# A change to a kernel

A Trainium2 kernel in raw Bass. Each change is traced through the code before it is run; then its result is given, and at the end why.

## The inputs

From the reference program:

~~~python
D_MODEL = 1024
BATCH = 1
SEQ = 512
DEPTH = 1
CHUNK = 64
POOL_WIDTH = 512
POOL_WINDOWS = (2, 4, 8, 16)
POOL_GROUPS = len(POOL_WINDOWS)
POOL_GROUP_DIM = POOL_WIDTH // POOL_GROUPS
MLSTM_WIDTH = 1024
MLSTM_HEADS = 4
MLSTM_HEAD_DIM = MLSTM_WIDTH // MLSTM_HEADS
CONV_WIDTH = 4
N_BRANCHES = 2
SPLITS = (POOL_WIDTH,
          POOL_WIDTH + MLSTM_WIDTH,
          POOL_WIDTH + 2 * MLSTM_WIDTH,
          POOL_WIDTH + 3 * MLSTM_WIDTH,
          POOL_WIDTH + 3 * MLSTM_WIDTH + 2 * MLSTM_HEADS)
IN_COLS = SPLITS[-1] + N_BRANCHES * D_MODEL
N_EXPERTS = 32
TOP_K = 4
D_FF = D_MODEL
SWIGLU_ALPHA = 1.702
SWIGLU_LIMIT = 7.0
EXPERT_BLOCK = 128
LN_EPS = 1e-5
DEEPNORM_ALPHA = (2.0 * DEPTH) ** 0.25
DEEPNORM_BETA = (8.0 * DEPTH) ** -0.25
kernel_name = 'hybrid_pool_mlstm_moe_encoder'
~~~

The reference program's inputs, by name, type and shape:

~~~text
x: float32 [1, 512, 1024]
ln0_g: float32 [1024]
ln0_b: float32 [1024]
w_in: float32 [1, 1024, 5640]
conv_w: float32 [1, 4, 1024]
conv_b: float32 [1, 1024]
w_q: float32 [1, 4, 256, 256]
w_k: float32 [1, 4, 256, 256]
b_if: float32 [1, 8]
mh_gain: float32 [1, 1024]
w_pool: float32 [1, 4, 128, 128]
b_pool: float32 [1, 512]
ls_pool: float32 [1, 512]
w_branch_pool: float32 [1, 512, 1024]
w_branch_mlstm: float32 [1, 1024, 1024]
w_out: float32 [1, 1024, 1024]
ln1_g: float32 [1, 1024]
ln1_b: float32 [1, 1024]
w_router: float32 [1, 1024, 32]
b_router: float32 [1, 32]
w_e1: float32 [1, 32, 1024, 2048]
b_e1: float32 [1, 32, 2048]
w_e2: float32 [1, 32, 1024, 1024]
b_e2: float32 [1, 32, 1024]
ln2_g: float32 [1, 1024]
ln2_b: float32 [1, 1024]
~~~

## The kernel

This version passes the check below. Parts that the changes do not touch are left out, as marked.

~~~python
from contextlib import ExitStack
import concourse.bass as bass
from concourse import mybir
F32 = mybir.dt.float32
U32 = mybir.dt.uint32
I32 = mybir.dt.int32
ALU = mybir.AluOpType
ACT = mybir.ActivationFunctionType
X_AXIS = mybir.AxisListType.X
P = 128
BANK = 512
def build_program(nc, A, out):
    _, S, D = A["x"].shape
    NT = S // P
    KD = D // P
    _, TAPS, MW = A["conv_w"].shape
    _, H, DH, _ = A["w_q"].shape
    _, PG, PGD, _ = A["w_pool"].shape
    PW = PG * PGD
    _, _, E = A["w_router"].shape
    FF = A["w_e2"].shape[2]
    KF = FF // P
# ... lines 23 to 25 left out
    TOPK = 4
# ... lines 27 to 40 left out
    VW = DH + 1
    W_COLS = NT * S - P * NT * (NT - 1) // 2
    CAP = P
    ROUNDS = S // CAP
    N_ITER = ROUNDS * E
    NO_TOKEN = 1 << 20
    CG = 4
    TB = P // CG
    NB = CAP // TB
    HW_ = 2 * FF // CG
    YW = D // CG
# ... lines 52 to 56 left out
    x1_dram = nc.dram_tensor("x1_rows", (S, D), F32, kind="Internal").ap()
# ... lines 58 to 64 left out
    with ExitStack() as ctx:
        def sb(name, cols, dt=F32, parts=P):
            return ctx.enter_context(nc.sbuf_tensor(name, [parts, cols], dt))
        def sem(name):
            return ctx.enter_context(nc.semaphore(name))
# ... lines 70 to 72 left out
        W1_COLS, W2_COLS = KD * 2 * FF, KF * D
        XT_AT = D
        B1_AT = XT_AT + KD * CAP
        B2_AT = B1_AT + 2 * HW_
        HID_AT = B2_AT + 2 * YW
        HID_COLS = NB * HW_ // 2
        Y_AT = HID_AT + 5 * HID_COLS
        REST_COLS = max(Y_AT + NB * YW, RING * KD * PANEL + MC * S)
        big = sb("big", W1_COLS + W2_COLS + P)
        rest = sb("rest", REST_COLS)
        gate_area = sb("gate_area", KD * S)
        P1 = sb("P1", NT * S)
        hn = sb("hn", NT * DH)
        ident = sb("ident", P)
        tri = sb("tri", P)
        tri_strict = sb("tri_strict", P)
        ones = sb("ones", BANK)
# ... lines 90 to 97 left out
        stat = sb("stat", 96)
# ... lines 99 to 108 left out
        itern = sb("itern", TOPK * NT)
        slot_id = sb("slot_id", TOPK * NT)
        slot = sb("slot", NB, U32)
        quarter = sb("quarter", 1)
# ... lines 113 to 118 stand in the diff
            for s in shape:
                n *= s
            v = t[:, at:at + n]
            if len(shape) == 2:
                return v.rearrange("p (a b) -> p a b", a=shape[0])
            if len(shape) == 3:
                return v.rearrange("p (a b c) -> p a b c", a=shape[0], b=shape[1])
# ... lines 126 to 139 stand in the diff
        h0T = cut(big, 0, KD, S)
        uT = cut(big, U_AT, MC, UST)
        hnT = uT
        v_sb = cut(big, V_AT, NT, H, VW)
        mixT = cut(big, MIX_AT, PG, S)
        pT = cut(big, P_AT, PG, PST)
        P0 = cut(big, P_AT, NT, S)
        pool_w = cut(big, Q_AT, PG, S)
        qT = cut(big, Q_AT, EC, S)
        kT = cut(big, K_AT, EC, S)
        wqk = cut(big, QK_AT, 2 * H, EC, DH)
        wtmp = cut(big, TMP_AT, W_COLS)
        wout = cut(big, P_AT, KD, D)
        sig = cut(big, TMP_AT, 2, 2 * BANK)
        sig_o = [gate_area[:, MERGE_ROWS * P:MERGE_ROWS * P + S], big[:, SIG_O_AT:SIG_O_AT + S]]
        ring = cut(rest, 0, RING, KD, PANEL)
        last_v = cut(rest, (H - 1) * KD * PANEL, KD, PANEL + 2 * H)
        GAIN_ROW = 64
        gain_col, bias_col = (chan[:, GAIN_ROW + KD * n:GAIN_ROW + KD * (n + 1)] for n in range(2))
        if_tok = cut(if_rows, 0, NT, 2 * H)
# ... lines 160 to 166 stand in the diff
        tile_stats = cut(stat, 0, NT, 16)
        var_all, rstd_all, newton_all = (tile_stats[:, :, c:c + 1] for c in (13, 14, 15))
        XTAB_AT = 2
        SLOTS_AT = XTAB_AT + NB * N_ITER
# ... lines 171 to 177 stand in the diff
        spread = P1[:, SPREAD_AT:IOTA_AT]
        iota_row = P1[:, IOTA_AT:IOTA_AT + P]
        chosen = cut(P1, IOTA_AT + P, TOPK, E)
        place_oh = cut(gate_area, 0, NT * TOPK, P)
        iter_oh = cut(gate_area, NT * TOPK * P, NT * TOPK, P)
# ... lines 183 to 185 left out
        wpool = big[:, SIG_O_AT:SIG_O_AT + PG * PGD]
        onehot = hn[:, 0:TOPK * NT * E]
        logits, mask, chosen_rank, rank_tmp = (hn[:, NT * E * n:NT * E * (n + 1)] for n in range(TOPK, TOPK + 4))
        colv = cut(cols, 0, NT, 2 * H)
        wrv = cut(wr, 0, KD, E)
        SPARE_AT = Y_AT + NB * YW
        PAIRS, HOME = KD // 2, 1
        W2_UNITS = 2
# ... lines 194 to 200 stand in the diff
            if k // 2 < HOME:
                return W1[:, k, HW_ * g:HW_ * (g + 1)]
            at_col = 2 * FF * (k % 2) + HW_ * g
            for piece in spare[k // 2 - HOME]:
                if at_col < piece.shape[1]:
                    return piece[:, at_col:at_col + HW_]
# ... lines 207 to 213 stand in the diff
        first_xT = cut(rest, HID_AT + 4 * HID_COLS, KD, NB, TB)
        b1_raw = rest[:, B1_AT:B1_AT + HW_]
        b1_all = rest[:, B1_AT + HW_:B1_AT + 2 * HW_]
        b2_raw = rest[:, B2_AT:B2_AT + YW]
        b2_all = rest[:, B2_AT + YW:B2_AT + 2 * YW]
        gS = cut(rest, HID_AT, NB, HW_ // 2)
        lS = cut(rest, HID_AT + HID_COLS, NB, HW_ // 2)
        sS = cut(rest, HID_AT + 2 * HID_COLS, NB, HW_ // 2)
# ... lines 222 to 242 left out
        ps = ctx.enter_context(nc.psum_tensor("ps", [P, 8, BANK], F32))
# ... lines 244 to 278 left out
        gemm_out = sem("gemm_out")
# ... lines 280 to 292 left out
        hout_ready = sem("hout_ready")
        gate_done = sem("gate_done")
        gate_ready = sem("gate_ready")
        y_done = sem("y_done")
        merged_ready = sem("merged_ready")
        wo_done = sem("wo_done")
        wo_read = sem("wo_read")
# ... lines 300 to 303 left out
        logits_done = sem("logits_done")
        router_exp = sem("router_exp")
        dist_ready = sem("dist_ready")
        mask_ready = sem("mask_ready")
        rank_done = sem("rank_done")
        rank_read = sem("rank_read")
        pos_ready = sem("pos_ready")
# ... lines 311 to 316 stand in the diff
        spread_done = sem("spread_done")
        tables_ready = sem("tables_ready")
        bias_zeroed = sem("bias_zeroed")
# ... lines 320 to 322 left out
        xg_landed = sem("xg_landed")
        w1_landed = [sem(f"w1_landed{k}") for k in range(PAIRS)]
        spare_landed = [sem(f"spare_landed{k}") for k in range(PAIRS - HOME)]
        w2_landed = [sem(f"w2_landed{u}") for u in range(W2_UNITS)]
# ... lines 327 to 329 left out
        w2_used = sem("w2_used")
        x_tr = sem("x_tr")
        xT_ready = sem("xT_ready")
        xT_turned = sem("xT_turned")
        aT_turned = sem("aT_turned")
        xT_half = sem("xT_half")
# ... lines 336 to 381 left out
        S_AT = [(2, 0), (3, 0), (4, 0), (4, 256)]
# ... lines 383 to 389 left out
        def _(sp):
            def load_x(i):
                sp.dma_start(X0v[:, i, :], x_rows[P * i:P * (i + 1), :]).then_inc(x_landed[i], 16)
            load_x(0)
            for j, name in enumerate(("ln0_g", "ln0_b")):
                sp.dma_start(chan_rows[GAIN_ROW + KD * j:GAIN_ROW + KD * (j + 1), :], A[name].rearrange("(c p) -> c p", p=P)).then_inc(ln0_rows_landed, 16)
            for n, (_, c0, _) in enumerate(PANELS):
                if n >= RING:
                    sp.wait_ge(gemm_done, at[PANEL_LAST[n - RING]] + 1)
                if n == H - 1:
                    sp.dma_start(last_v[:, :, 0:PANEL], w_in_k[:, :, c0:c0 + PANEL]).then_inc(ring_landed[n], 16)
                    sp.dma_start(last_v[:, :, PANEL:PANEL + 2 * H], w_in_k[:, :, COL_IF:COL_IF + 2 * H]).then_inc(wif_landed, 16)
                else:
                    sp.dma_start(ring[:, n % RING], w_in_k[:, :, c0:c0 + PANEL]).then_inc(ring_landed[n % RING], 16)
                if n < NT - 1:
                    load_x(n + 1)
                if n == H - 1:
                    sp.dma_start(gain[:], A["ln0_g"].rearrange("(a d) -> a d", a=1).broadcast_to([P, D])).then_inc(ln_landed, 16)
                    sp.dma_start(bias[:], A["ln0_b"].rearrange("(a d) -> a d", a=1).broadcast_to([P, D])).then_inc(ln_landed, 16)
                if n == H - 1:
                    sp.dma_start(chan_rows[0:TAPS * MC, :], A["conv_w"][0].rearrange("t (c p) -> (t c) p", p=P)).then_inc(small_landed, 16)
                    r0 = TAPS * MC
                    for name, n in (("conv_b", MC), ("mh_gain", MC), ("b_pool", PG), ("ls_pool", PG)):
                        sp.dma_start(chan_rows[r0:r0 + n, :], A[name][0].rearrange("(c p) -> c p", p=P)).then_inc(small_landed, 16)
                        r0 += n
                    for j in range(2):
                        sp.dma_start(gate_b[F_AT * j:F_AT * j + H, j:j + 1], A["b_if"][0, H * j:H * (j + 1)].rearrange("(h a) -> h a", a=1)).then_inc(small_landed, 16)
                    sp.dma_start(wrv, A["w_router"][0].rearrange("(k p) e -> p k e", p=P)).then_inc(router_landed, 16)
                    sp.dma_start(br[:], A["b_router"][0:1, :].broadcast_to([P, E])).then_inc(router_landed, 16)
                if n == 5:
                    sp.wait_ge(h0_ready, NT)
                    sp.dma_start(gain[:], A["ln1_g"].broadcast_to([P, D])).then_inc(ln1_landed, 16)
                    sp.dma_start(bias[:], A["ln1_b"].broadcast_to([P, D])).then_inc(ln1_landed, 16)
                if n == 5:
                    sp.dma_start(cut(wpool, 0, PG, PGD), A["w_pool"][0].rearrange("g c d -> c g d")).then_inc(wpool_landed, 16)
                if n == 7:
                    for h in range(H):
                        for j, name in enumerate(("w_q", "w_k")):
                            sp.dma_start(wqk[:, 2 * h + j], A[name][0, h].rearrange("(c p) e -> p c e", p=P)).then_inc(wqk_landed, 16)
            w_bp = A["w_branch_pool"][0].rearrange("(k p) n -> p k n", p=P)
            w_bm = A["w_branch_mlstm"][0].rearrange("(k p) n -> p k n", p=P)
            for m in range(KD):
# ... lines 432 to 439 left out
                for k0, src in ((0, w_in_k[:, :, COL_G + P * m:COL_G + P * (m + 1)]),
                                (KD, w_in_k[:, :, COL_G + D + P * m:COL_G + D + P * (m + 1)]),
                                (2 * KD, w_bp[:, :, P * m:P * (m + 1)]),
                                (2 * KD + PG, w_bm[:, :, P * m:P * (m + 1)])):
                    nk = src.shape[1]
                    sp.dma_start(t[:, k0:k0 + nk, :], src).then_inc(merge_landed[s], 16)
                if m == 1:
                    sp.wait_ge(gemm_done, len(order))
                    sp.dma_start(wout, A["w_out"][0].rearrange("(k p) n -> p k n", p=P)).then_inc(wout_landed, 16)
            sp.wait_ge(merged_ready, KD)
            def first_rows(e):
# ... lines 451 to 486 stand in the diff
            n_it = sp.snap(sp.value_load(more_iter[0:1, 0:1], min_val=0, max_val=(ROUNDS - 1) * E) + E)
            with sp.Fori(1, n_it - 2) as it:
                load_w1(it + 1, sp.snap((it + 1) % E))
                load_w2(it, sp.snap(it % E))
            for k in range(PAIRS):
                if k == PAIRS // 2:
                    load_w2(n_it - 2, E - 2)
# ... lines 494 to 504 left out
            for i in range(NT):
                for n in range(D // BANK):
                    sp.wait_ge(out_ready, 2 * i + n + 1)
                    sp.dma_start(out_rows[P * i:P * (i + 1), BANK * n:BANK * (n + 1)], X0v[:, i, BANK * n:BANK * (n + 1)]).then_inc(out_stored, 16)
            sp.wait_ge(out_stored, 32 * NT)
        @block.gpsimd
        def _(pool):
            n_step = [0]
            def step(ins):
                n_step[0] += 1
                ins.then_inc(pool_step, 1)
                pool.wait_ge(pool_step, n_step[0])
# ... lines 517 to 519 left out
            nc.gpsimd.memset(ones[:], 1.0).then_inc(consts_made, 1)
            nc.gpsimd.memset(uT[:, :, 0:CPAD], 0.0).then_inc(pads_made, 1)
            nc.gpsimd.memset(pT[:, :, 0:PAD], 0.0).then_inc(pads_made, 1)
            nc.gpsimd.memset(v_sb[:, :, :, DH:VW], 1.0).then_inc(pads_made, 1)
# ... lines 524 to 539 left out
            nc.gpsimd.memset(stat[:, 67:68], 0.0).then_inc(consts_made, 1)
# ... lines 541 to 555 left out
                nc.gpsimd.tensor_tensor(pool_w[:, g, :], pool_w[:, g, :], pT[:, g, PAD:PST], ALU.subtract).then_inc(pooled_ready, 1)
            pool.wait_ge(pv_done, H * NT)
            step(nc.gpsimd.iota(iota_row, pattern=[[1, P]], base=0, channel_multiplier=0, allow_small_or_imprecise_dtypes=True))
            step(nc.gpsimd.memset(spread, 1.0))
# ... lines 560 to 579 stand in the diff
                pool.wait_ge(idx_ready, it)
                own_wait()
                for b in range(NB):
                    pool.indirect_dma_start(out=xq[:, b, :], out_offset=None, in_=x1_quarters,
                                            in_offset=bass.IndirectOffsetOnAxis(ap=idx[:, b:b + 1], axis=0),
                                            bounds_check=S * CG - 1, oob_is_err=False).then_inc(xg_landed, 16)
            def scatter(it):
                pool.wait_ge(y_ready, it + 1)
                own_wait()
                nc.gpsimd.tensor_copy(slot[:], slot_table[:, bass.ds(it * NB - NB, NB)]).then_inc(slot_ready, 1)
                pool.wait_ge(slot_ready, it)
                own_wait()
                for b in range(NB):
# ... lines 593 to 601 stand in the diff
            step(nc.gpsimd.memset(fourth, 1.0))
            step(nc.gpsimd.affine_select(out=fourth, in_=fourth, compare_op=ALU.is_ge, fill=0.0, base=0,
                                         pattern=[[-TOPK, TB]], channel_multiplier=1))
            step(nc.gpsimd.affine_select(out=fourth, in_=fourth, compare_op=ALU.is_ge, fill=0.0, base=TOPK - 1,
                                         pattern=[[TOPK, TB]], channel_multiplier=-1))
            step(nc.gpsimd.memset(no_rows, 0.0))
            nc.gpsimd.memset(last_gate, 0.0).then_inc(late_consts, 1)
            nc.gpsimd.tensor_copy(last_slot, slot_table[:, bass.ds(n_it * NB - NB, NB)]).then_inc(last_slots, 1)
            pool.wait_ge(last_slots, 1)
            own_wait()
            for b in range(NB):
                pool.indirect_dma_start(out=y_quarters, out_offset=bass.IndirectOffsetOnAxis(ap=last_slot[:, b:b + 1], axis=0),
                                        in_=no_rows, in_offset=None,
                                        bounds_check=S * TOPK * CG - 1, oob_is_err=False).then_inc(last_zeroed, 16)
# ... lines 616 to 621 left out
            pool.indirect_dma_start(out=last_gate, out_offset=None, in_=gate_of_row,
                                    in_offset=bass.IndirectOffsetOnAxis(ap=last_row, axis=0),
                                    bounds_check=S * TOPK - 1, oob_is_err=False).then_inc(last_gates, 16)
# ... lines 625 to 627 left out
        def _(act):
            n_step = [0]
            def step(ins):
                n_step[0] += 1
                ins.then_inc(act_step, 1)
                act.wait_ge(act_step, n_step[0])
            def rstd(n):
# ... lines 635 to 637 left out
                act.activation(stat[:, s0 + 14:s0 + 15], stat[:, s0 + 14:s0 + 15], ACT.Exp, scale=-0.5).then_inc(rstd_ready, 1)
# ... lines 639 to 652 left out
            def take_v(n):
                i, h = V_ORDER[n] % NT, V_ORDER[n] // NT
                if h == H - 1:
                    act.wait_ge(gemm_done, at[("v", V_ORDER[n])] + 1)
                    act.activation(if_tok[:, i, :], ps[:, n % 2, DH:DH + 2 * H], ACT.Copy).then_inc(if_out, 1)
# ... lines 658 to 660 left out
            act.activation(chan[:, GAIN_ROW:GAIN_ROW + 2 * KD], ps[:, 3, 0:2 * KD], ACT.Copy).then_inc(ln0_cols_ready, 1)
# ... lines 662 to 665 left out
            for i in range(NT):
# ... lines 667 to 671 left out
                else:
                    act.wait_ge(chan_tr, 1)
                    act.activation(chan[:, 0:CHANNEL_ROWS], ps[:, 3, 0:CHANNEL_ROWS], ACT.Copy).then_inc(chan_ready, 1)
# ... lines 675 to 707 left out
            act.wait_ge(pooled_ready, PG)
            act.wait_ge(mix_done, PG)
# ... lines 710 to 734 left out
            for i in range(NT):
                rstd(NORM1 + i)
                act.wait_ge(x1_ready, i + 1)
                act.dma_start(x1_dram[P * i:P * (i + 1), :], X0v[:, i, :]).then_inc(x1_stored, 16)
                act.wait_ge(x1_tr, i + 1)
# ... lines 740 to 745 stand in the diff
            n_it = act.snap(act.value_load(more_iter[0:1, 0:1], min_val=0, max_val=(ROUNDS - 1) * E) + E)
            def glu_sigmoid(it1):
                act.wait_ge(glu_ready, it1)
                act.activation(sS, gS, ACT.Sigmoid, scale=GLU_ALPHA).then_inc(sig_ready, 1)
            def load_b1(e):
                act.dma_start(b1_raw[0:P:TB, :],
                              A["b_e1"][0, bass.ds(e, 1), :].rearrange("a (g n) -> (a g) n", g=CG)).then_inc(b1_landed, 16)
# ... lines 753 to 760 stand in the diff
            act.wait_ge(b1_spread, 1)
            load_b1(1)
            glu_sigmoid(1)
            act.dma_start(gain[:], A["ln2_g"].broadcast_to([P, D])).then_inc(ln2_landed, 16)
            act.dma_start(bias[:], A["ln2_b"].broadcast_to([P, D])).then_inc(ln2_landed, 16)
# ... lines 766 to 769 left out
            act.activation(X0[:], X0[:], ACT.Copy, scale=DEEP_ALPHA).then_inc(x1_scaled, 1)
# ... lines 771 to 779 left out
            act.dma_start(main_rows.rearrange("p (j a) -> p j a", a=1),
                          main_dram.rearrange("(j t) (k a) -> (t k) j a", t=TB, a=1), allow_slow_non_contiguous=True).then_inc(main_landed, 16)
# ... lines 782 to 785 left out
            for g in range(2, CG):
                for b in range(NB):
                    act.activation(yL[TB * b:TB * (b + 1), g, :], yS[TB * g:TB * (g + 1), b, :], ACT.Copy).then_inc(late_moved, 1)
            act.preload_act_table_set("natural_log_exp_and_others")
            for i in range(NT):
# ... lines 791 to 793 left out
                act.activation(stat[:, s0 + 14:s0 + 15], stat[:, s0 + 14:s0 + 15], ACT.Exp, scale=-0.5).then_inc(rstd2_ready, 1)
        @block.vector
        def _(dve):
            n_step = [0]
            def step(ins):
                n_step[0] += 1
                ins.then_inc(dve_step, 1)
                dve.wait_ge(dve_step, n_step[0])
# ... lines 802 to 805 left out
            def close_statistics(n, pieces):
                s0 = 16 * (n % 4)
                step(nc.vector.bn_aggr(stat[:, s0 + 12:s0 + 14], stat[:, s0:s0 + 6 * pieces]))
                nc.vector.tensor_scalar(stat[:, s0 + 13:s0 + 14], stat[:, s0 + 13:s0 + 14], LN_EPS, None, ALU.add).then_inc(var_ready, 1)
# ... lines 810 to 829 left out
            for i in range(NT):
# ... lines 831 to 834 left out
                nc.vector.tensor_scalar(t, t, stat[:, 16 * i + 12:16 * i + 13], y, ALU.subtract, ALU.mult).then_inc(xhat_ready, 1)
# ... lines 836 to 881 left out
            def head_p(h):
# ... lines 883 to 885 left out
                for j in range(NT):
# ... lines 887 to 889 left out
                    b, c0 = S_AT[j]
                    nc.vector.tensor_tensor(Pm[h % 2][:, j, P * j:S], ps[:, b, c0:c0 + S - P * j], w, ALU.mult).then_inc(p_ready, 1)
            def head_norm(h):
                for i in range(NT):
# ... lines 894 to 901 left out
                    nc.vector.tensor_scalar(hnv[:, i, :], acc_ps[:, 0:DH], stat[:, 65:66], None, ALU.mult).then_inc(num_read, 1)
# ... lines 903 to 931 left out
            for m in range(KD):
# ... lines 933 to 937 left out
                nc.vector.tensor_tensor(mergedT[:, m, :], g[:, 0:S], g[:, BANK:BANK + S], ALU.add).then_inc(merged_ready, 1)
            topv, topiv, tf, gw = cut(top, 0, NT, 8), cut(topi, 0, NT, 8), cut(topf, 0, NT, TOPK), cut(gatew, 0, NT, TOPK)
            oh = cut(onehot, 0, NT, TOPK, E)
            experts = iota_e[:].rearrange("p (a e) -> p a e", a=1)
            def top_experts(i):
                lg = logits[:, E * i:E * (i + 1)]
                dve.wait_ge(logits_done, i + 1)
                step(nc.vector.tensor_tensor(lg, ps[:, 6, E * i:E * (i + 1)], br[:], ALU.add))
                step(nc.vector.max(topv[:, i, :], lg))
                step(nc.vector.max_index(topiv[:, i, :], topv[:, i, :], lg))
                step(nc.vector.tensor_copy(tf[:, i, :], topiv[:, i, 0:TOPK]))
                step(nc.vector.tensor_tensor(oh[:, i], experts.broadcast_to([P, TOPK, E]),
# ... lines 950 to 961 stand in the diff
                step(nc.vector.tensor_scalar(ci, rk, 1.0 / CAP, 0.5 / CAP - 0.5, ALU.mult, ALU.add))
                step(nc.vector.tensor_scalar(pl, ri, float(1 - NB * TB), None, ALU.mult))
                step(nc.vector.tensor_copy(rt, ci))
# ... lines 965 to 972 stand in the diff
            def layer_norm_1(i):
                t = X0v[:, i, :]
                for n in range(D // BANK):
                    dve.wait_ge(wo_done, 2 * i + n + 1)
                    half = t[:, BANK * n:BANK * (n + 1)]
                    nc.vector.scalar_tensor_tensor(out=half, in0=half, scalar=DEEP_ALPHA, in1=ps[:, 2 + 2 * (i % 2) + n, :],
                                                   op0=ALU.mult, op1=ALU.add).then_inc(wo_read, 1)
                    dve.wait_ge(wo_read, 2 * i + n + 1)
# ... lines 981 to 983 left out
                close_statistics(NORM1 + i, D // BANK)
                layer_norm_center(NORM1 + i, t)
                layer_norm_scale(NORM1 + i, t, x1_ready)
            dve.wait_ge(ln1_landed, 32)
            dve.wait_ge(router_landed, 32)
# ... lines 989 to 1013 stand in the diff
            gs = cut(gsum, 0, NT, 1)
# ... lines 1015 to 1022 stand in the diff
            def spread_b1(it1):
                dve.wait_ge(b1_landed, 16 * it1)
                nc.vector.memset(stat[:, 68:69], 0.0)
                nc.vector.stream_shuffle(b1_all, b1_raw, same_lane).then_inc(b1_spread, 1)
            def spread_b2(it):
                dve.wait_ge(y_ready, it)
                dve.wait_ge(b2_landed, 16 * it)
                nc.vector.memset(stat[:, 69:70], 0.0)
                nc.vector.stream_shuffle(b2_all, b2_raw, same_lane).then_inc(b2_spread, 1)
            def swiglu(it1, first=False):
                dve.wait_ge(w1_used, it1 * PAIRS)
                dve.wait_ge(b1_spread, it1)
# ... lines 1035 to 1038 left out
                dve.wait_ge(glu_biased, it1)
                nc.vector.tensor_scalar(gS, gS, GLU_LIMIT, None, ALU.min).then_inc(glu_ready, 1)
                nc.vector.tensor_tensor(lS, pair[:, :, :, 1], b1_pair[:, :, :, 1], ALU.add).then_inc(h_done, 1)
                dve.wait_ge(h_done, it1)
                nc.vector.tensor_scalar(lS, lS, GLU_LIMIT, -GLU_LIMIT, ALU.min, ALU.max).then_inc(lin_clipped, 1)
                dve.wait_ge(lin_clipped, it1)
                nc.vector.scalar_tensor_tensor(out=lS, in0=lS, scalar=1.0, in1=gS, op0=ALU.add, op1=ALU.mult).then_inc(lin_ready, 1)
                dve.wait_ge(lin_ready, it1)
                dve.wait_ge(sig_ready, it1)
                if not first:
                    dve.wait_ge(aT_turned, it1 - 1)
                nc.vector.tensor_tensor(aS, lS, sS, ALU.mult).then_inc(act_ready, 1)
# ... lines 1051 to 1057 stand in the diff
                dve.wait_ge(act_ready, it1)
                if into is aT:
                    dve.wait_ge(w2_used, it1 * W2_UNITS - W2_UNITS)
                nc.vector.memset(stat[:, 71:72], 0.0)
                nc.vector.transpose(into, aS.rearrange("p b (j a) -> p a b j", a=KF)).then_inc(aT_turned, 1)
            def take_y(it, first=False):
                dve.wait_ge(w2_used, it * W2_UNITS)
# ... lines 1065 to 1067 left out
                nc.vector.tensor_tensor(yS, ps[:, 4:6, :].rearrange("p a (b n) -> p (a b) n", n=YW),
                                        b2_all.rearrange("p (a n) -> p a n", a=1).broadcast_to([P, NB, YW]), ALU.add).then_inc(y_ready, 1)
# ... lines 1070 to 1082 left out
            def late_selections():
# ... lines 1084 to 1089 left out
                nc.vector.tensor_scalar(slot_gate, token_row, last_token, last_gate, ALU.is_equal, ALU.mult).then_inc(slot_gates, 1)
            def move_late_rows(g):
                for b in range(NB):
                    nc.vector.tensor_copy(yL[TB * b:TB * (b + 1), g, :], yS[TB * g:TB * (g + 1), b, :]).then_inc(late_moved, 1)
            nc.vector.memset(stat[:, 66:67], 0.0).then_inc(y_ready, 1)
            nc.vector.memset(stat[:, 72:73], 0.0).then_inc(h_read, 1)
# ... lines 1096 to 1125 left out
            def norm_2_center(i):
# ... lines 1127 to 1132 left out
                nc.vector.tensor_scalar(stat[:, s0 + 13:s0 + 14], stat[:, s0 + 13:s0 + 14], LN_EPS, None, ALU.add).then_inc(var2_ready, 1)
                step(nc.vector.scalar_tensor_tensor(out=X0v[:, i, :], in0=ps[:, b:b + 2, :].rearrange("p b n -> p (b n)"),
                                                    scalar=stat[:, s0 + 12:s0 + 13], in1=gain[:], op0=ALU.subtract, op1=ALU.mult))
            def norm_2_root(i):
# ... lines 1137 to 1143 left out
                for n in range(D // BANK):
                    t = X0v[:, i, BANK * n:BANK * (n + 1)]
                    nc.vector.scalar_tensor_tensor(out=t, in0=t, scalar=y, in1=bias[:, BANK * n:BANK * (n + 1)], op0=ALU.mult, op1=ALU.add).then_inc(out_ready, 1)
# ... lines 1147 to 1150 left out
        def _(pe):
            mm = nc.tensor.matmul
# ... lines 1153 to 1188 left out
            nc.tensor.transpose(ps[:, 3, 0:2 * KD], chan_rows[GAIN_ROW:GAIN_ROW + 2 * KD, :],
                                ident[GAIN_ROW:GAIN_ROW + 2 * KD, GAIN_ROW:GAIN_ROW + 2 * KD]).then_inc(ln0_tr, 1)
            h0_transposes(0)
            for i in range(NT):
# ... lines 1193 to 1197 left out
                else:
                    pe.wait_ge(small_landed, 16 * 7)
                    pe.wait_ge(ln0_cols_ready, 1)
                    nc.tensor.transpose(ps[:, 3, 0:CHANNEL_ROWS], chan_rows[0:CHANNEL_ROWS, :], ident[0:CHANNEL_ROWS, 0:CHANNEL_ROWS]).then_inc(chan_tr, 1)
# ... lines 1202 to 1205 left out
            for n in range(H, H + PW // PANEL + MW // PANEL):
# ... lines 1207 to 1216 left out
                if n == H + PW // PANEL + MW // PANEL - 1:
# ... lines 1218 to 1225 left out
                    for g in range(PG):
                        pe.wait_ge(pooled_ready, g + 1)
                        mm(ps[:, 4 + g, :], wpv[:, g, :], pool_w[:, g, :], start=True, stop=True).then_inc(mix_done, 1)
            def head_qk(h):
# ... lines 1230 to 1242 left out
                else:
                    pe.wait_ge(mixT_ready, PG)
                mm(ps[:, 5, :], cut(head_sel, 0, H, P)[0:H, h, :], m_row, start=True, stop=True).then_inc(mb_done, 1)
# ... lines 1246 to 1250 left out
                for j in range(NT):
                    b, c0 = S_AT[j]
# ... lines 1253 to 1284 left out
            def pool_product(m):
                if m == 0:
                    pe.wait_ge(mixT_ready, PG)
# ... lines 1288 to 1323 left out
            mk = cut(mask, 0, NT, E)
            def w_out_product(i, n, logits_of=None):
                if i >= 2:
                    pe.wait_ge(wo_read, 2 * (i - 2) + n + 1)
# ... lines 1328 to 1333 left out
                last.then_inc(wo_done, 1)
# ... lines 1335 to 1341 left out
            def router_logits(i):
# ... lines 1343 to 1347 left out
                last.then_inc(logits_done, 1)
            def ranks(i):
                pe.wait_ge(mask_ready, i + 1)
                if i >= 1:
                    pe.wait_ge(rank_read, i)
                for j in range(i + 1):
                    last = mm(ps[:, 7, E * i:E * (i + 1)], tri_strict[:] if j == i else ones[:, 0:P], mk[:, j, :], start=(j == 0), stop=(j == i))
                last.then_inc(rank_done, 1)
# ... lines 1356 to 1362 stand in the diff
            pe.wait_ge(gate_ready, KD - 1)
            for i in range(NT):
                w_out_product(i, 0)
                if i >= 1:
                    x1_transposes(i - 1)
# ... lines 1368 to 1403 stand in the diff
                    for g in range(CG):
                        w1 = first_quarter(k, g) if first else W1[:, k, HW_ * g:HW_ * (g + 1)]
                        last = mm(ps[TB * g:TB * (g + 1), h0 + b, :], rows[:, k, b, :], w1,
# ... lines 1407 to 1409 left out
            def fc1_rows(it1, blocks, k0, first=False):
                k = k0 // 2
                if k < HOME:
                    pe.wait_ge(w1_landed[k], 16 * it1)
                elif first:
                    pe.wait_ge(spare_landed[k - HOME], 16 * len(spare[k - HOME]))
                else:
                    pe.wait_ge(w1_landed[k], 16 * it1 - 16)
                with pe.If(blocks > 2):
                    with pe.If(blocks > 3):
                        fc1_block(3, k0, first)
                    fc1_block(2, k0, first)
                with pe.If(blocks > 1):
                    fc1_block(1, k0, first)
                fc1_block(0, k0, first, used=True)
            def fc2_block(b, k0, k1, used=False, first=False, acts=aT):
# ... lines 1426 to 1430 left out
                if used:
                    last.then_inc(w2_used, 1)
            def fc2(it, blocks, acts=aT):
                pe.wait_ge(w2_landed[0], 16 * it)
# ... lines 1435 to 1443 left out
                pe.wait_ge(w2_landed[1], 16 * it)
# ... lines 1445 to 1450 left out
                fc2_block(0, 4, 8, used=True, acts=acts)
            def blocks_of(n):
                return pe.value_load(blocks[0:1, bass.ds(n, 1)], min_val=1, max_val=NB)
# ... lines 1454 to 1465 stand in the diff
                pe.wait_ge(h_read, it)
                fc1_rows(it + 1, blocks1, 0)
                fc1_rows(it + 1, blocks1, 2)
                blocks2 = blocks_of(it - 1)
                for k0 in range(4, KD, 2):
                    fc1_rows(it + 1, blocks1, k0)
# ... lines 1472 to 1522 left out
def kernel(**inputs):
# ... lines 1524 to 1532 left out
    shape = inputs["x"].shape
# ... lines 1534 to 1537 left out
~~~

## The check

Each version is built for the chip and then run in the instruction-level simulator with its race detector on. The run must end, and the outputs must be finite and agree with the reference within bounds. A version can fail by a data race, a semaphore race, a deadlock, NaN or inf, wrong values, a read of memory that it has not written, or a refusal by the build. The simulator fills memory that was never written with NaN and refuses most reads of bytes that still belong to an earlier tile.

## Change 1, to the kernel above

~~~diff
--- before.py
+++ after.py
@@ -113,6 +113,7 @@
         cnt = sb("cnt", E + 8)
         more_iter = sb("more_iter", 1, I32)
         idx = sb("idx", NB, U32)
+        first_rank = stat[:, 80:80 + NT]
         blocks = m_line[:, 0:ROUNDS * E].bitcast(I32)
         def cut(t, at, *shape):
             n = 1
@@ -126,14 +127,14 @@
             return v
         U_AT = KD * S
         V_AT = U_AT + MC * UST
-        MIX_AT = V_AT + NT * H * VW
-        P_AT = MIX_AT + PG * S
+        P_AT = V_AT + NT * H * VW
         Q_AT = P_AT + PG * PST
         K_AT = Q_AT + EC * S
         QK_AT = Q_AT + PG * S
         TMP_AT = QK_AT + 2 * H * EC * DH
         SIG_O_AT = TMP_AT + W_COLS
-        assert SIG_O_AT + S <= W1_COLS + W2_COLS + P and P_AT + KD * D <= TMP_AT
+        MIX_AT = SIG_O_AT + S
+        assert MIX_AT + PG * S <= W1_COLS + W2_COLS + P and P_AT + KD * D <= TMP_AT
         UC_AT = RING * KD * PANEL
         MERGE_ROWS = 2 * KD + PG + MC
         X0v = cut(X0, 0, NT, D)
@@ -160,7 +161,8 @@
         ucT = cut(rest, UC_AT, MC, S)
         mergedT = ucT
         merge_w = [cut(gate_area, 0, MERGE_ROWS, P), cut(rest, 0, MERGE_ROWS, P)]
-        x1T = [cut(rest, HID_AT + KD * P * b, KD, P) for b in range(2)]
+        x1T = [cut(rest, XT_AT + KD * P * b, KD, P) for b in range(2)]
+        pick = cut(rest, 0, NT, P)
         Pm = [P0, cut(P1, 0, NT, S)]
         hnv = cut(hn, 0, NT, DH)
         m_row = m_line[0:H, :]
@@ -171,7 +173,6 @@
         FLOAT_AT = SLOTS_AT + NB * N_ITER
         SPREAD_AT = FLOAT_AT + N_ITER
         IOTA_AT = SPREAD_AT + NB * P
-        idx_table = P1[:, 0:1].bitcast(U32)
         x_table = P1[:, XTAB_AT:SLOTS_AT].bitcast(U32)
         slot_table = P1[:, SLOTS_AT:FLOAT_AT].bitcast(U32)
         slots_f = P1[:, FLOAT_AT:SPREAD_AT]
@@ -194,7 +195,7 @@
         W2_ROWS = KF // W2_UNITS
         spare = [[gate_area[:, 0:4 * FF]], [gain[:], bias[:], rest[:, SPARE_AT:SPARE_AT + 2 * FF]],
                  [rest[:, HID_AT:HID_AT + 4 * FF]]]
-        FIRST_ORDER = [0, 2, 3, 1]
+        FIRST_ORDER = [0, 3, 2, 1]
         FIRST_BANK = 4
         assert SPARE_AT + 2 * FF <= REST_COLS and len(spare) == PAIRS - HOME and FF == D and 4 * FF <= 4 * HID_COLS
         def first_quarter(k, g):
@@ -207,7 +208,9 @@
                 at_col -= piece.shape[1]
         W1 = cut(big, 0, KD, 2 * FF)
         W1_pairs = cut(big, 0, PAIRS, 4 * FF)
-        W2 = cut(big, W1_COLS, KF, D)
+        W2_AT = W1_COLS + P
+        assert W2_AT + KF * D // 2 >= P_AT + KD * D and XT_AT + 2 * KD * P <= HID_AT
+        W2 = cut(big, W2_AT, KF, D)
         xg = cut(rest, 0, D)
         xq = cut(rest, 0, NB, YW)
         xT = cut(rest, XT_AT, KD, NB, TB)
@@ -311,6 +314,8 @@
         dispatch_consts = sem("dispatch_consts")
         counted = sem("counted")
         slots_done = sem("slots_done")
+        first_ranked = sem("first_ranked")
+        picked = sem("picked")
         x1_scaled = sem("x1_scaled")
         combined = sem("combined")
         slots_read = sem("slots_read")
@@ -451,36 +456,42 @@
                 return A["w_e1"][0, e].rearrange("(p a) n -> p (a n)", p=P)
             def load_pair(e, k):
                 sp.dma_start(W1_pairs[:, k, :], first_rows(e)[:, 4 * FF * k:4 * FF * (k + 1)]).then_inc(w1_landed[k], 16)
-            def load_spare(k):
-                rows = first_rows(0)
-                c0 = 4 * FF * k
+            def load_first_pair(k):
+                rows = A["w_e1"][0, 0].rearrange("(k p) n -> p k n", p=P)
+                if k < HOME:
+                    sp.dma_start(W1[:, 2 * k:2 * k + 2, :], rows[:, 2 * k:2 * k + 2, :]).then_inc(w1_landed[k], 16)
+                    return
+                c0 = 0
                 for piece in spare[k - HOME]:
-                    sp.dma_start(piece, rows[:, c0:c0 + piece.shape[1]]).then_inc(spare_landed[k - HOME], 16)
-                    c0 += piece.shape[1]
+                    n = piece.shape[1]
+                    if n > 2 * FF:
+                        sp.dma_start(piece.rearrange("p (k n) -> p k n", n=2 * FF), rows[:, 2 * k:2 * k + 2, :]).then_inc(spare_landed[k - HOME], 16)
+                    else:
+                        sp.dma_start(piece, rows[:, 2 * k + c0 // (2 * FF), c0 % (2 * FF):c0 % (2 * FF) + n]).then_inc(spare_landed[k - HOME], 16)
+                    c0 += n
             def load_w1(it, e):
                 for k in range(PAIRS):
                     sp.wait_ge(w1_used, PAIRS * it - PAIRS + k + 1)
                     load_pair(e, k)
-            def load_w2(it, e, first=False):
+            def load_w2_rows(e, u):
+                sp.dma_start(W2[:, W2_ROWS * u:W2_ROWS * (u + 1), :],
+                             A["w_e2"][0, e].rearrange("(p a) n -> p a n", p=P)[:, W2_ROWS * u:W2_ROWS * (u + 1), :]).then_inc(w2_landed[u], 16)
+            def load_w2(it, e):
                 for u in range(W2_UNITS):
-                    if not first:
-                        sp.wait_ge(w2_used, W2_UNITS * it - W2_UNITS + u + 1)
-                    sp.dma_start(W2[:, W2_ROWS * u:W2_ROWS * (u + 1), :],
-                                 A["w_e2"][0, e].rearrange("(p a) n -> p a n", p=P)[:, W2_ROWS * u:W2_ROWS * (u + 1), :]).then_inc(w2_landed[u], 16)
-            for k in range(HOME):
-                load_pair(0, k)
+                    sp.wait_ge(w2_used, W2_UNITS * it - W2_UNITS + u + 1)
+                    load_w2_rows(e, u)
+            load_first_pair(0)
+            load_first_pair(3)
             load_pair(1, 1)
             load_pair(1, 2)
+            load_w2_rows(0, 1)
             sp.wait_ge(wo_done, 2 * NT)
-            load_w2(0, 0, first=True)
+            load_w2_rows(0, 0)
             load_pair(1, 3)
             sp.wait_ge(x1_ready, NT)
-            load_spare(2)
-            sp.wait_ge(logits_done, NT)
+            load_first_pair(2)
             sp.wait_ge(slots_done, 1)
-            sp.wait_ge(xg_landed, 16)
-            load_spare(3)
-            load_spare(1)
+            load_first_pair(1)
             sp.wait_ge(w1_used, 1)
             load_pair(1, 0)
             sp.wait_ge(iter_ready, 1)
@@ -560,20 +571,15 @@
             sv = spread.rearrange("p (b g t) -> p b g t", b=NB, g=CG)
             nc.gpsimd.affine_select(out=sv, in_=sv, compare_op=ALU.is_equal, fill=0.0, base=0,
                                     pattern=[[-1, NB], [0, CG], [-NB, TB]], channel_multiplier=1).then_inc(dispatch_consts, 1)
-            pool.wait_ge(wo_done, 2 * NT)
+            pool.wait_ge(logits_done, NT)
             nc.gpsimd.memset(rest[:, B1_AT:HID_AT], 0.0).then_inc(bias_zeroed, 1)
+            pool.wait_ge(x_tr, 1)
             step(nc.gpsimd.memset(xg, 0.0))
             pool.wait_ge(x1_stored, 16 * NT)
-            pool.wait_ge(tables_ready, 1)
             def own_wait():
                 pool.sem_inc(pool_mark, 1)
-            pool.indirect_dma_start(out=xg, out_offset=None, in_=x1_dram,
-                                    in_offset=bass.IndirectOffsetOnAxis(ap=idx_table[:, 0:1], axis=0),
-                                    bounds_check=S - 1, oob_is_err=False).then_inc(xg_landed, 16)
             def gather(it, first=False):
-                if first:
-                    pool.wait_ge(x_tr, 1)
-                else:
+                if not first:
                     pool.wait_ge(xT_turned, it - 1)
                 own_wait()
                 nc.gpsimd.tensor_copy(idx[:], x_table[:, bass.ds(it * NB, NB)]).then_inc(idx_ready, 1)
@@ -593,9 +599,9 @@
                     pool.indirect_dma_start(out=y_quarters, out_offset=bass.IndirectOffsetOnAxis(ap=slot[:, b:b + 1], axis=0),
                                             in_=yS[:, b, :], in_offset=None,
                                             bounds_check=S * TOPK * CG - 1, oob_is_err=False).then_inc(y_stored, 16)
+            pool.wait_ge(tables_ready, 1)
+            gather(1, first=True)
             pool.wait_ge(tables_ready, 2)
-            gather(1, first=True)
-            pool.wait_ge(tables_ready, 3)
             n_it = pool.snap(pool.value_load(more_iter[0:1, 0:1], min_val=0, max_val=(ROUNDS - 1) * E) + E)
             gather(2)
             step(nc.gpsimd.iota(token_row, pattern=[[1, S]], base=0, channel_multiplier=0, allow_small_or_imprecise_dtypes=True))
@@ -740,6 +746,8 @@
                 if i >= 2:
                     act.wait_ge(logits_done, i - 1)
                 act.activation(x1T[i % 2], ps[:, 0:2, :].rearrange("p b (c t) -> p (b c) t", t=P), ACT.Copy).then_inc(x1T_ready, 1)
+            act.wait_ge(x_tr, 1)
+            act.activation(first_xT[:, 0:KD // 2].rearrange("p c b t -> p (c b t)"), ps[:, 2, :], ACT.Copy).then_inc(xT_ready, 1)
             act.wait_ge(dist_ready, 1)
             act.activation(gatew[:], gatew[:], ACT.Exp).then_inc(router_exp, 1)
             act.wait_ge(iter_ready, 1)
@@ -753,8 +761,6 @@
             def load_b2(e):
                 act.dma_start(b2_raw[0:P:TB, :],
                               A["b_e2"][0, bass.ds(e, 1), :].rearrange("a (g n) -> (a g) n", g=CG)).then_inc(b2_landed, 16)
-            act.wait_ge(x_tr, 1)
-            act.activation(first_xT[:, 0:KD // 2].rearrange("p c b t -> p c t b"), ps[:, 6, :].rearrange("p (c t b) -> p c t b", t=TB, b=NB), ACT.Copy).then_inc(xT_ready, 1)
             act.wait_ge(bias_zeroed, 1)
             load_b1(0)
             load_b2(0)
@@ -950,12 +956,19 @@
                                              tf[:, i, :].rearrange("p (k a) -> p k a", a=1).broadcast_to([P, TOPK, E]), ALU.is_equal))
                 nc.vector.tensor_reduce(mask[:, E * i:E * (i + 1)].rearrange("p (e a) -> p e a", a=1), oh[:, i].rearrange("p k e -> p e k"),
                                         X_AXIS, ALU.add).then_inc(mask_ready, 1)
+            def pick_first(i):
+                if i == 0:
+                    dve.wait_ge(dispatch_consts, 1)
+                dve.wait_ge(rank_done, i + 1)
+                nc.vector.scalar_tensor_tensor(out=first_rank[:, i:i + 1], in0=ps[:, 7, E * i:E * i + 1], scalar=1.0, in1=mask[:, E * i:E * i + 1],
+                                               op0=ALU.add, op1=ALU.mult).then_inc(first_ranked, 1)
+                dve.wait_ge(first_ranked, i + 1)
+                nc.vector.tensor_scalar(pick[:, i, :], iota_row, 1.0, first_rank[:, i:i + 1], ALU.add, ALU.is_equal).then_inc(picked, 1)
+                rp = ps[:, 7, E * i:E * (i + 1)].rearrange("p (a e) -> p a e", a=1)
+                nc.vector.tensor_tensor(chosen, oh[:, i], rp.broadcast_to([P, TOPK, E]), ALU.mult).then_inc(rank_read, 1)
             def places(i):
-                dve.wait_ge(rank_done, i + 1)
-                rp = ps[:, 7, E * i:E * (i + 1)].rearrange("p (a e) -> p a e", a=1)
                 rk, rt = chosen_rank[:, TOPK * i:TOPK * (i + 1)], rank_tmp[:, TOPK * i:TOPK * (i + 1)]
                 pl, ri, ci = place[:, TOPK * i:TOPK * (i + 1)], rank_int[:, 0:TOPK], rank_int[:, TOPK:2 * TOPK]
-                nc.vector.tensor_tensor(chosen, oh[:, i], rp.broadcast_to([P, TOPK, E]), ALU.mult).then_inc(rank_read, 1)
                 dve.wait_ge(rank_read, i + 1)
                 step(nc.vector.tensor_reduce(rk.rearrange("p (k a) -> p k a", a=1), chosen, X_AXIS, ALU.add))
                 step(nc.vector.tensor_scalar(ri, rk, 1.0 / TB, 0.5 / TB - 0.5, ALU.mult, ALU.add))
@@ -965,8 +978,6 @@
                 step(nc.vector.scalar_tensor_tensor(out=pl, in0=rk, scalar=float(NB), in1=pl, op0=ALU.mult, op1=ALU.add))
                 step(nc.vector.scalar_tensor_tensor(out=itern[:, TOPK * i:TOPK * (i + 1)], in0=rt, scalar=float(E), in1=tf[:, i, :], op0=ALU.mult, op1=ALU.add))
                 step(nc.vector.scalar_tensor_tensor(out=pl, in0=rt, scalar=float(-NB), in1=pl, op0=ALU.mult, op1=ALU.add))
-                if i == 0:
-                    dve.wait_ge(dispatch_consts, 1)
                 for n in range(TOPK * i, TOPK * (i + 1)):
                     nc.vector.tensor_scalar(place_oh[:, n, :], iota_row, place[:, n:n + 1], None, ALU.is_equal).then_inc(pos_ready, 1)
                     nc.vector.tensor_scalar(iter_oh[:, n, :], iota_row, itern[:, n:n + 1], slot_id[:, n:n + 1], ALU.is_equal, ALU.mult).then_inc(pos_ready, 1)
@@ -989,25 +1000,28 @@
             for i in range(NT):
                 layer_norm_1(i)
                 if i >= 1:
+                    pick_first(i - 1)
                     places(i - 1)
             top_experts(NT - 1)
-            places(NT - 1)
+            pick_first(NT - 1)
             dve.wait_ge(counted, 1)
-            step(nc.vector.tensor_reduce(cnt[:, E:E + 1], ps[:, 3, 0:E], X_AXIS, ALU.max))
-            dve.wait_ge(slots_done, 1)
-            nc.vector.tensor_scalar(idx_table, ps[:, 2, 0:1], 1.0 / TOPK, NO_TOKEN / TOPK - 0.375, ALU.mult, ALU.add).then_inc(tables_ready, 1)
-            nc.vector.tensor_scalar(slots_f, ps[:, 2, 0:N_ITER], float(NO_TOKEN), None, ALU.add).then_inc(slots_read, 1)
+            step(nc.vector.tensor_reduce(cnt[:, E:E + 1], ps[:, 1, 0:E], X_AXIS, ALU.max))
             step(nc.vector.tensor_scalar(more_iter[0:1, :], cnt[0:1, E:E + 1], 1.0 / CAP, 0.5 * (CAP - 1) / CAP - 1.0, ALU.mult, ALU.add))
             blocksv = cut(blocks, 0, ROUNDS, E)
             for r in range(ROUNDS):
-                step(nc.vector.tensor_scalar(blocksv[0:1, r, :], ps[0:1, 3, 0:E], 1.0 / TB, (0.5 * (TB - 1) - CAP * r) / TB, ALU.mult, ALU.add))
+                step(nc.vector.tensor_scalar(blocksv[0:1, r, :], ps[0:1, 1, 0:E], 1.0 / TB, (0.5 * (TB - 1) - CAP * r) / TB, ALU.mult, ALU.add))
             step(nc.vector.tensor_scalar(blocks[0:1, :], blocks[0:1, :], 1.0, float(NB), ALU.max, ALU.min))
             nc.vector.tensor_scalar(more_iter[0:1, :], more_iter[0:1, :], float(E), None, ALU.mult).then_inc(iter_ready, 1)
+            dve.wait_ge(x_tr, 1)
+            nc.vector.tensor_copy(first_xT[:, KD // 2:KD].rearrange("p c b t -> p (c b t)"), ps[:, 3, :]).then_inc(xT_half, 1)
+            places(NT - 1)
+            dve.wait_ge(slots_done, 1)
+            nc.vector.tensor_scalar(slots_f, ps[:, 0, 0:N_ITER], float(NO_TOKEN), None, ALU.add).then_inc(slots_read, 1)
             dve.wait_ge(spread_done, 1)
             xtv = x_table.rearrange("p (n b) -> p b n", b=NB)
-            step(nc.vector.tensor_scalar(xtv, ps[:, 5, :].rearrange("p (b n) -> p b n", b=NB), 1.0 / TOPK, -0.375, ALU.mult, ALU.add))
+            step(nc.vector.tensor_scalar(xtv, ps[:, 1, :].rearrange("p (b n) -> p b n", b=NB), 1.0 / TOPK, -0.375, ALU.mult, ALU.add))
             nc.vector.tensor_scalar(x_table, x_table, float(CG), quarter[:, 0:1], ALU.mult, ALU.add).then_inc(tables_ready, 1)
-            nc.vector.tensor_scalar(slot_table.rearrange("p (n b) -> p b n", b=NB), ps[:, 5, :].rearrange("p (b n) -> p b n", b=NB),
+            nc.vector.tensor_scalar(slot_table.rearrange("p (n b) -> p b n", b=NB), ps[:, 1, :].rearrange("p (b n) -> p b n", b=NB),
                                     float(CG), quarter[:, 0:1], ALU.mult, ALU.add).then_inc(tables_ready, 1)
             nc.vector.tensor_tensor(gw, topv[:, :, 0:TOPK], topv[:, :, 0:1].broadcast_to([P, NT, TOPK]), ALU.subtract).then_inc(dist_ready, 1)
             dve.wait_ge(router_exp, 1)
@@ -1015,8 +1029,6 @@
             step(nc.vector.tensor_reduce(gs, gw, X_AXIS, ALU.add))
             step(nc.vector.reciprocal(gs, gs))
             step(nc.vector.tensor_tensor(gw, gw, gs.broadcast_to([P, NT, TOPK]), ALU.mult))
-            dve.wait_ge(x_tr, 1)
-            nc.vector.tensor_copy(first_xT[:, KD // 2:KD].rearrange("p c b t -> p c t b"), ps[:, 7, :].rearrange("p (c t b) -> p c t b", t=TB, b=NB)).then_inc(xT_half, 1)
             dve.wait_ge(iter_ready, 1)
             n_it = dve.snap(dve.value_load(more_iter[0:1, 0:1], min_val=0, max_val=(ROUNDS - 1) * E) + E)
             same_lane = [0] * TB
@@ -1051,7 +1063,7 @@
             def turn_x(it1, first=False):
                 if not first:
                     dve.wait_ge(w1_used, it1 * PAIRS - PAIRS)
-                dve.wait_ge(xg_landed, it1 * (16 * NB) + (16 - 16 * NB))
+                dve.wait_ge(xg_landed, it1 * (16 * NB) - 16 * NB)
                 nc.vector.memset(stat[:, 70:71], 0.0)
                 nc.vector.transpose(xT, xq.rearrange("p b (j a) -> p a b j", a=KD)).then_inc(xT_turned, 1)
             def turn_a(it1, into=aT):
@@ -1356,7 +1368,7 @@
             def slots(i):
                 for n in range(TOPK * i, TOPK * (i + 1)):
                     pe.wait_ge(pos_ready, 2 * n + 2)
-                    last = mm(ps[:, 2, 0:N_ITER], place_oh[:, n, :], iter_oh[:, n, :], start=(n == 0), stop=(n == TOPK * NT - 1))
+                    last = mm(ps[:, 0, 0:N_ITER], place_oh[:, n, :], iter_oh[:, n, :], start=(n == 0), stop=(n == TOPK * NT - 1))
                 return last
             pe.wait_ge(wout_landed, 16)
             pe.wait_ge(router_landed, 32)
@@ -1368,36 +1380,36 @@
                 w_out_product(i, 1, logits_of=i - 1 if i >= 1 else None)
                 if i >= 1:
                     ranks(i - 1)
-            for i in range(NT - 2):
-                slots(i)
+            def first_tokens(i, k0, k1):
+                pe.wait_ge(picked, i + 1)
+                for k in range(k0, k1):
+                    last = mm(ps[:, 2 + k // 4, P * (k % 4):P * (k % 4 + 1)], X0v[:, i, P * k:P * (k + 1)], pick[:, i, :],
+                              start=(i == 0 and k % 4 == 0), stop=(i == NT - 1), skip_group_check=True)
+                return last
             def keep_clock(n):
                 for _ in range(n):
                     mm(ps[:, 4, 0:P], ident[:], ident[:], start=True, stop=True)
-            pe.wait_ge(wo_read, 2 * NT - 1)
-            keep_clock(10)
+            pe.wait_ge(wo_read, 2 * (NT - 1))
+            first_tokens(0, 0, KD)
+            first_tokens(1, 0, KD)
+            pe.wait_ge(wo_read, 2 * NT)
+            keep_clock(6)
             x1_transposes(NT - 1)
-            keep_clock(4)
+            first_tokens(2, 0, KD // 2)
             router_logits(NT - 1)
-            keep_clock(5)
+            first_tokens(2, KD // 2, KD)
+            slots(0)
             ranks(NT - 1)
-            slots(NT - 2)
             for j in range(NT):
-                last = mm(ps[:, 3, 0:E], ones[:, 0:P], mk[:, j, :], start=(j == 0), stop=(j == NT - 1))
+                last = mm(ps[:, 1, 0:E], ones[:, 0:P], mk[:, j, :], start=(j == 0), stop=(j == NT - 1))
             last.then_inc(counted, 1)
-            keep_clock(3)
-            slots(NT - 1).then_inc(slots_done, 1)
-            pe.wait_ge(slots_read, 1)
-            sv = cut(P1, SPREAD_AT, NB, P)
-            for b in range(NB):
-                last = mm(ps[:, 5, N_ITER * b:N_ITER * (b + 1)], sv[:, b, :], slots_f, start=True, stop=True)
-            last.then_inc(spread_done, 1)
-            keep_clock(14)
-            def x_transposes(it1):
-                pe.wait_ge(xg_landed, 16 * it1)
-                rows = xg.rearrange("p (n a) -> p n a", a=KD)
-                for k in range(KD):
-                    last = nc.tensor.transpose(ps[:, 6 + k // 4, P * (k % 4):P * (k % 4 + 1)], rows[:, :, k], ident[:])
-                last.then_inc(x_tr, 1)
+            first_tokens(NT - 1, 0, KD).then_inc(x_tr, 1)
+            def spread_slots():
+                pe.wait_ge(slots_read, 1)
+                sv = cut(P1, SPREAD_AT, NB, P)
+                for b in range(NB):
+                    last = mm(ps[:, 1, N_ITER * b:N_ITER * (b + 1)], sv[:, b, :], slots_f, start=True, stop=True)
+                last.then_inc(spread_done, 1)
             def fc1_block(b, k0, first, used=False):
                 rows, h0, end = (first_xT, FIRST_BANK, 2 * FIRST_ORDER[-1] + 1) if first else (xT, 0, KD - 1)
                 for k in range(k0, k0 + 2):
@@ -1454,12 +1466,17 @@
             pe.wait_ge(iter_ready, 1)
             n_it = pe.snap(pe.value_load(more_iter[0:1, 0:1], min_val=0, max_val=(ROUNDS - 1) * E) + E)
             first_blocks = blocks_of(0)
-            x_transposes(1)
-            keep_clock(5)
+            slots(1)
+            slots(2)
+            pe.wait_ge(rank_read, NT)
             pe.wait_ge(xT_ready, 1)
             pe.wait_ge(xT_half, 1)
-            for k in FIRST_ORDER:
-                fc1_rows(1, first_blocks, 2 * k, first=True)
+            fc1_rows(1, first_blocks, 2 * FIRST_ORDER[0], first=True)
+            slots(NT - 1).then_inc(slots_done, 1)
+            fc1_rows(1, first_blocks, 2 * FIRST_ORDER[1], first=True)
+            spread_slots()
+            fc1_rows(1, first_blocks, 2 * FIRST_ORDER[2], first=True)
+            fc1_rows(1, first_blocks, 2 * FIRST_ORDER[3], first=True)
             with pe.Fori(1, n_it - 1) as it:
                 blocks1 = blocks_of(it)
                 pe.wait_ge(xT_turned, it)
~~~

### Trace

1. Hunks in diff order.
 - `first_rank` is new: stat columns 80 to 83.
 - `MIX_AT` moves behind `SIG_O_AT + S`; `P_AT` moves down to `V_AT + NT * H * VW`; the assert changes. Touches `mixT`, `pT`, `P0`, `pool_w`, `qT`, `kT`, `wqk`, `wtmp`, `wout`, `sig`, `sig_o` and `wpool` in `big`.
 - `x1T` moves to `XT_AT`; `pick` is new at rest 0; `idx_table` is removed.
 - `FIRST_ORDER` becomes 0, 3, 2, 1; W2 moves to `W1_COLS + P`.
 - New semaphores `first_ranked` and `picked`.
 - SP: first-expert loads use a (k p) row layout; W2 unit 1 and pair 3 load earlier.
 - Pool: first indirect gather removed; `xg` memset after `x_tr`; `tables_ready` counts fall by one.
 - ACT and DVE: `first_xT` is filled from banks 2 and 3; `pick_first` is new; tables come from banks 0 and 1; the `xg_landed` count loses 16.
 - PE: `first_tokens` selects tokens by matmul; slots go to bank 0, counts and spread to bank 1; fc1 is interleaved.

2. Layout of `big`. KD=8, S=512, MC=8, NT=4, H=4, VW=257. `W_COLS` = 2048 - 128*6 = 1280, and `QK_AT = Q_AT + PG * S` with 4096 columns of `wqk`. All from `TMP_AT` upward is relative: `SIG_O_AT` = TMP_AT + 1280, `MIX_AT` = TMP_AT + 1792, and `mixT` ends at TMP_AT + 3840. The assert bounds the end against 16384 + 8192 + 128 = 24704. With UST near 515 and PST near 528, TMP_AT is about 20584 and the end about 24424, so the build has room.

3. Does anything else reach past `MIX_AT`? `wtmp` has 1280 columns and stops at SIG_O_AT. `wpool` has PG*PGD = 512 columns and stops exactly at MIX_AT, as does `sig_o[1]`. `sig = cut(big, TMP_AT, 2, 2 * BANK)` has 2*1024 = 2048 columns and ends at TMP_AT + 2048. That is 256 columns past MIX_AT. So columns 768 to 1023 of `sig[1]` are columns 0 to 255 of `mixT` group 0. In the old layout mixT lay below P_AT, so this tail of `sig` met nothing of mixT.

4. Are both live together? `mixT` feeds the pool branch: `def pool_product(m):` opens with `if m == 0: pe.wait_ge(mixT_ready, PG)`, and SP fetches `w_bp[:, :, P * m:P * (m + 1)]` for each m in `range(KD)`. So mixT stays live from m=0 through m=7. The merge ends each m with `tensor_tensor(mergedT[:, m, :], g[:, 0:S], g[:, BANK:BANK + S], ALU.add)`. `g` is 2*BANK wide, the shape of one half of `sig`, and two PSUM inputs would be read wrongly by VectorE according to the Trainium skill's PSUM page, which fits an SBUF `g`. The lines binding `g` and writing the sigmoids (710 to 734, 933 to 936) are left out; the printed names and shapes point to `sig[m % 2]`.

5. By hand. m=0: `sig[0]` is TMP_AT to TMP_AT+1023, clear of mixT. m=1: `sig[1]` is TMP_AT+1024 to TMP_AT+2047; its second gate half covers columns 512 to 1023, of which 768 to 1023 land on mixT[0][0:256]. pool_product(2) through pool_product(7) still need those. m=3, 5 and 7 repeat it. Nothing rewrites mixT afterwards.

6. Race or only wrong values? ACT's sigmoid follows a `gate_done` wait, and DVE's product into `g` must follow PE's products. PE need only respect PSUM reuse and merge-weight slots; no printed wait makes pool products wait for the sigmoid write of an alias. Per the architecture page of the Trainium skill, the engines run in parallel and only semaphores order them. The left-out waits could order some pairs, but ordering every odd m's write against every read would still leave sigmoid values in the token columns 0 to 255 of pool group 0. An unordered pair of PE read and ACT or DVE write is the likelier first report.

7. `wout` at P_AT spans 8192 columns, about 12328 to 20520. `load_pair(1, 2)` ends at 12288, below it. W2 unit 1 starts at 16512 + 4096 = 20608, above it, so its early load is safe after `merged_ready` reaches KD. Unit 0 and pair 3 wait on `wo_done`. W2 ends at 24704, the exact width of `big`. Closed.

8. `x1T` spans rest 1024 to 3071 and HID_AT is 3584. Pool's bias memset from 2048 waits `logits_done` NT, after PE read the last x1T. `pick` occupies rest 0 to 511; the `xg` memset over it waits `x_tr`, which the last first_tokens matmul posts. Closed.

9. Does `first_tokens` meet LayerNorm's reads of banks 2 and 3? Tile i=2 uses banks 2 and 3, i=3 uses 4 and 5. `pe.wait_ge(wo_read, 2 * (NT - 1))` is 6, covering i=2. X0v rows reach PE after `picked` i+1, which DVE issues after layer_norm_1(i). start is set at i=0 with k%4==0 only; the zero region clears once per bank and the other three column blocks then overwrite. All four token tiles add, so both banks are complete at x_tr.

10. Bank 0 and bank 1 are freed by the x1T copies: router_logits(3) follows them, and slots(0) and the counts follow that. spread_slots overwrites bank 1 after `slots_read`, which DVE posts after reading the counts. Closed.

11. Semaphore counts: `xg_landed` starts at NB DMAs for gather 1, and turn_x(it1) needs 64*it1 - 64; turn_x(2) needs 64. `tables_ready` is 1 after x_table, 2 after slot_table, matching Pool. `spare_landed` counts follow piece counts: 1, 3, 1. `iter_ready` precedes `places(NT - 1)`, and PE's slots(3) waits `pos_ready`, which DVE produces after copying `first_xT`; no cycle appears.

12. FIRST_ORDER: home pair 0 and spare pair 3 load early, pair 1 (gate_area) waits slots_done, and PE runs slots(3) before the second fc1 group, so place_oh is free. Closed.

13. Weighing: the new dispatch path closes in the printed lines. The one finding is MIX_AT, 256 columns inside `sig`, with mixT live across all eight merge steps. The forecast is a data race between the gate writes into `sig[1]` and PE's reads of `mixT`, with wrong values as the consequence if the race were masked.

Verdict before the run: it fails with a data race (chance of passing: 8 in 100).

### Result

The version failed with a data race.

~~~text
RaceCondition: Single-core race (core 0)
WRITE(big) without proper synchronization with prior op READ(big) which is PE instruction #527, but this WRITE is only synchronized with PE instructions through #518.
Prior Instruction I-3041 :  PE Matmult wait:S[gemm_out]>=60 out=[dt.float32@ps_set:[[4096, 128], [1, 512]]] in=[dt.float32@big_set+22384:[[24704, 128], [1, 512]], dt.float32@rest_set+2048:[[12288, 128], [1, 128]]] start_tensor_calc=True stop_tensor_calc=False tile_size=(128, 128) tile_position=(0, 0) 
Current Instruction I-924 : ACT Activation wait:S[hout_ready]>=8 out=[dt.float32@big_set+21616:[[24704, 128], [1, 1024]]] in=[dt.float32@ps_set+3072:[[4096, 128], [1, 1024]], 0, 1, 0] func=ActivationFunctionType.Sigmoid  update:S[gate_ready]++1
~~~

## Trying a fix

Step 5 found this fault. The ACT sigmoid's `big_set+21616`, 1024 wide, is `sig[1]` with `TMP_AT` 20592; PE's read at 22384 is `mixT` group 0. They share columns 22384 to 22639. `MIX_AT` has to start where `sig` ends, at 22640, within 24704 columns.

~~~diff
--- before.py
+++ after.py
@@ -134,5 +134,5 @@
         TMP_AT = QK_AT + 2 * H * EC * DH
         SIG_O_AT = TMP_AT + W_COLS
-        MIX_AT = SIG_O_AT + S
+        MIX_AT = TMP_AT + 4 * BANK
         assert MIX_AT + PG * S <= W1_COLS + W2_COLS + P and P_AT + KD * D <= TMP_AT
         UC_AT = RING * KD * PANEL
~~~

`sig` and `mixT` become disjoint, and `wpool` and `sig_o[1]` still stop below `mixT`. Its end is 22640 + 2048 = 24688, inside 24704, so the assert holds with 16 columns left. W2 unit 1 covers this range only after `merged_ready` reaches KD. The remaining risk is a second fault in the new dispatch, such as a left-out use of stat columns 80 to 83; its printed waits and counts close. Chance of passing: 77 in 100.

The patched version passed the check.

The run confirms that the overlap was the whole failure seen by this check; it does not show the patched version on a chip, where it was not run. The patch cures the fault by placement alone, adds no wait and gives up no part of the change. "has to start where `sig` ends" is too narrow: any start from 22640 to 22656 fits. The assert still does not compare `MIX_AT` with `TMP_AT + 4 * BANK`, and could.

## Why change 1 failed

Two views of one buffer that hold different data on the same partitions and are live together need disjoint columns. Waits alone would not be enough here, since later values of m still read `mixT`. Before the change, `MIX_AT` sat below `P_AT`, so the same Sigmoid met no `mixT`. A chip would be harmed (not run): the Trainium skill's architecture page says engines synchronize only through semaphores, and even in an ordered run sigmoid values would replace columns still to be read.

The trace in hindsight. Step 3 decided it, and steps 4 to 6 carried it to the race. The "about 20584" and "about 24424" of step 2 were estimates resting on left-out UST and PST; the true values are 20592 and 24432. Steps 4 and 5 guessed the left-out sigmoid lines; the result settles that ACT writes all 1024 columns of `sig[1]`, and that no left-out wait orders this pair. The 12328 and 20520 of step 7 also rest on left-out constants. The pass of the patched version agrees with step 13 that the rest of the change closes under this check.

To carry over. When a buffer is moved inside a hand-laid-out area, compare its whole range with the full extent of every view cut from that area, whatever offset the view starts at, not only with the next named offset, and check which of the views that share columns with it are live at the same time.
